# A change to a kernel

A Trainium2 kernel in Tile. Each change is traced through the code before it is run; then its result is given, and at the end why.

## The inputs

From the reference program:

~~~python
D_MODEL = 1024
BATCH = 1
SEQ = 512
DEPTH = 1
EPS = 1e-6
A_HEAD_DIM = 64
A_HEADS_PER_GROUP = 4
A_GROUPS = ((128, 1), (512, 4), (2048, 16))
A_HEADS = A_HEADS_PER_GROUP * len(A_GROUPS)
A_WIDTH = A_HEADS * A_HEAD_DIM
A_OUT = A_HEADS_PER_GROUP * A_HEAD_DIM
A_ROT_DIM = A_HEAD_DIM // 4
A_ROPE_THETA = 500000.0
B_HEADS = 8
B_NOPE = 64
B_ROPE = 32
B_QK = B_NOPE + B_ROPE
B_V = 64
B_Q_RANK = 512
B_KV_RANK = 256
B_ROPE_THETA = 10000.0
B_BLOCK = 128
B_OUT = B_HEADS * B_V
D_FF = 4 * D_MODEL
IN_A = 3 * A_WIDTH
IN_B = B_Q_RANK + B_KV_RANK + B_ROPE
IN_G = 2 * D_MODEL
IN_TOTAL = IN_A + IN_B + IN_G
CHUNK = 64
Q_BLOCK = 128
NEG_BIG = -1e30
EXP_CLIP = 60.0
D_MIX = D_MODEL
N_MIXERS = 4
GROUP_W = D_MIX // N_MIXERS
S5_CH = 16
S5_GROUPS = GROUP_W // S5_CH
S5_STATE = 64
S5_DT_MIN = 1e-3
S5_DT_MAX = 1e-1
HG_HEADS = 4
HG_DH = GROUP_W // HG_HEADS
FOX_HEADS = 4
FOX_DH = GROUP_W // FOX_HEADS
ML_HEADS = 4
ML_DH = GROUP_W // ML_HEADS
ML_CONV = 4
F32 = jnp.float32
def setup_inputs(seed=0):
    out = dict(first_inputs(seed))
    for name, value in second_inputs(seed + 1).items():
        if name != "x":
            out[name + "_2"] = value
    return out
def setup_inputs(seed=0):
    import zlib
    import numpy as np
    out = dict(_drawn_inputs(seed))
    spreads = {}
    factors = {'b_gate': 7.981,
     's5_lambda_re_2': 64.0,
     's5_c_re_2': 2.726,
     'mix_gain_2': 5.301,
     'ln_mix_pre_2': 3.481,
     'ln_mix_post_2': 4.694,
     'ln_ffn_pre_2': 4.369,
     'ln_ffn_post_2': 22.994,
     's5_b_re_2': 2.791,
     's5_b_im_2': 2.947,
     's5_c_im_2': 5.696}
    for name, (base, spread) in spreads.items():
        noise = np.random.default_rng([zlib.crc32(name.encode()), seed]).standard_normal(out[name].shape)
        drawn = base * np.exp(spread * noise) if base else spread * noise
        out[name] = jnp.asarray(drawn.astype(out[name].dtype))
    for name, factor in factors.items():
        out[name] = (out[name] * factor).astype(out[name].dtype)
    return out
~~~

## The kernel

This version passes the check below. Parts that the changes do not touch are left out, as marked.

~~~python
import math
from contextlib import ExitStack, contextmanager
import numpy as np
import concourse.bass as bass
import concourse.tile as tile
from concourse import mybir
from concourse._compat import with_exitstack
F32 = mybir.dt.float32
F32R = mybir.dt.float32r
BF16 = mybir.dt.bfloat16
U32 = mybir.dt.uint32
I32 = mybir.dt.int32
AF = mybir.ActivationFunctionType
OP = mybir.AluOpType
AX = mybir.AxisListType
D = 1024
T = 512
KD = D // 128
# ... lines 19 to 25 stand in the diff
    u = {}
    qkv = {"q": 0, "k": 768, "v": 1536}
    def rows(k0, n):
        return [128 * (k0 + i) for i in range(n)]
    for g in range(3):
        for nm in ("q", "k", "v"):
            c = list(range(qkv[nm] + 256 * g, qkv[nm] + 256 * g + 256))
            if nm == "v" and g == 0:
                c += list(range(3072, 3104))
            for h, (k0, n) in enumerate(TMK[len(c)]):
                u[f"A{nm}{g}", h] = ("w_in", rows(k0, n), c)
    for m in range(6):
        u["Bz", m] = ("w_in", rows(0, 8), list(range(2304 + 128 * m, 2432 + 128 * m)))
    heads = lambda hs, w, c0, n: [w * h + c0 + i for h in hs for i in range(n)]
    u["uqr"] = ("mla_w_uq", rows(0, 4), heads(range(8), 96, 64, 32))
    u["uv"] = ("mla_w_ukv", rows(0, 2), heads(range(8), 128, 64, 64))
    for p in range(4):
        u["uq", p] = ("mla_w_uq", rows(0, 4), heads((2 * p, 2 * p + 1), 96, 0, 64))
        u["uk", p] = ("mla_w_ukv", rows(0, 2), heads((2 * p, 2 * p + 1), 128, 0, 64))
    for m in range(16):
        u["G", m] = ("w_in", rows(0, 8), list(range(3104 + 128 * m, 3232 + 128 * m)))
    for q in range(2):
        u["oa", q] = ("w_o_a", rows(0, 2), list(range(512 * q, 512 * q + 512)))
    for q in range(4):
        u["ob", q] = ("w_o_b", rows(0, 4), list(range(256 * q, 256 * q + 256)))
    def output(nm, w, ks):
        for f in range(2):
            for i in range(0, len(ks), 2):
                u[nm, f, i // 2] = (w, [128 * k for k in ks[i:i + 2]], list(range(512 * f, 512 * f + 512)))
# ... lines 55 to 61 stand in the diff
                    u[(nm, g), k] = (w, rows(k0 + k, 1), list(range(D)))
    output("out", "w_out", range(8))
    for m in range(32):
        u["ff1", m] = ("w_ff1", rows(0, 8), list(range(128 * m, 128 * m + 128)))
    grouped("ff2", "w_ff2", FF1)
    for nm, c0 in (("s5u", 0), ("hq", 256), ("hf", 512), ("fq", 1280), ("fk", 1536), ("mq", 2052), ("mk", 2308)):
        for m in range(2):
            u[nm, m] = ("w_in_2", rows(0, 8), list(range(c0 + 128 * m, c0 + 128 * m + 128)))
    for nm, c0 in (("hi", 768), ("hg", 1024), ("fv", 1792), ("mv", 2564), ("mo", 2820)):
        c = list(range(c0, c0 + 256))
        if nm == "hi":
            c += list(range(2048, 2052)) + list(range(3076, 3084))
        for h, (k0, n) in enumerate(TMK[len(c)]):
            u[nm, h] = ("w_in_2", rows(k0, n), c)
    output("out2", "w_out_2", (0, 1, 2, 3, 6, 7, 4, 5))
    for m in range(22):
        u["gate", m] = ("w_ffn_gate_2", rows(0, 8), list(range(128 * m, 128 * m + 128)))
        u["up", m] = ("w_ffn_up_2", rows(0, 8), list(range(128 * m, 128 * m + 128)))
    grouped("down", "w_ffn_down_2", FF2)
    return u
UNITS = _units()
UOFF = {}
_o = 0
for _k, (_w, _r, _c) in UNITS.items():
    UOFF[_k] = _o
    _o += 128 * len(_r) * len(_c)
WTOTAL = _o
# ... lines 89 to 96 left out
GV = ("norm_mix_post", "norm_mlp_post", "ln_mix_post_2", "ln_ffn_post_2")
def _rope(tok, theta, rot):
    half = rot // 2
    f = np.float32
    inv = f(theta) ** (-(np.arange(half, dtype=f) * f(2.0) / f(rot)))
# ... lines 102 to 141 left out
def pack(inp):
    inp = {k: np.asarray(v) for k, v in inp.items()}
    inp = {k: (v[0] if k.endswith("_2") else v) for k, v in inp.items()}
    wp = np.empty(WTOTAL, np.float32)
    for k, (w, r, c) in UNITS.items():
        a = inp[w]
        o = UOFF[k]
        n = 128 * len(r) * len(c)
        c0 = c[0]
        cs = slice(c0, c0 + len(c)) if c == list(range(c0, c0 + len(c))) else c
        blk = np.stack([a[i:i + 128][:, cs] for i in r], 1)
        wp[o:o + n] = blk.reshape(-1)
    pv = np.zeros((128, NPV), np.float32)
    for k, (o, n) in PV.items():
        pv[:, o:o + n] = inp[k].reshape(n, 128).T
    xT = np.ascontiguousarray(inp["x"].reshape(T, KD, 128).transpose(2, 1, 0))
# ... lines 158 to 163 left out
    def gn(a):
        return a.reshape((8, 2) + a.shape[1:]).transpose((1, 2, 0) + tuple(range(3, a.ndim + 1))).reshape(
# ... lines 166 to 173 left out
    put("d", np.ascontiguousarray(inp["s5_d_2"].reshape(8, 32).T))
# ... lines 175 to 177 left out
    return {"xT": xT, "xt": np.ascontiguousarray(inp["x"].reshape(T, D)), "gv": gv, "wp": wp, "pv": pv, "cst": np.ascontiguousarray(cst), "p2": p2, "hm": _hmasks()}
@with_exitstack
def program(ctx: ExitStack, tc: tile.TileContext, A, out):
    nc = tc.nc
    PE, ACT, DVE, POOL = nc.tensor, nc.scalar, nc.vector, nc.gpsimd
    GLOBAL = {"xs": 16, "h": 8, "g": 18}
    WB = (3, 5)
    HEAD = 5
    cp = ctx.enter_context(tc.tile_pool(name="cst", bufs=1))
    wpool = ctx.enter_context(tc.tile_pool(name="w", bufs=1))
    gpool = ctx.enter_context(tc.tile_pool(name="glob", bufs=1))
    psum = ctx.enter_context(tc.tile_pool(name="ps", bufs=1, space=bass.MemoryType.PSUM))
    dram = ctx.enter_context(tc.tile_pool(name="scr", bufs=1, space=bass.MemoryType.DRAM))
    class CTX:
        pass
    @contextmanager
    def phase(name, **bufs):
        with ExitStack() as st:
            CTX.bufs = bufs
            for a, n in (("cp", "c"), ("sp", "s"), ("up", "u")):
                setattr(CTX, a, st.enter_context(tc.tile_pool(name=f"{n}_{name}", bufs=1, reuse_waits="tile")))
            yield
    def u(nm="u", dt=F32, tag="u"):
        if tag in GLOBAL:
            return gpool.tile([128, 512], dt, name=nm, tag=tag, bufs=GLOBAL[tag])
        return CTX.up.tile([128, 512], dt, name=nm, tag=tag, bufs=CTX.bufs[tag])
    def acc():
        return psum.tile([128, 512], F32, name="acc", tag="acc", bufs=4)
    def mps():
        return psum.tile([128, 512], F32, name="mps", tag="mps", bufs=2)
    def ops():
        return psum.tile([128, 512], F32, name="ops", tag="ops", bufs=2)
    def small(n, nm="s", bufs=8, p=128):
        return CTX.sp.tile([p, n], F32, name=nm, tag=f"s{nm}", bufs=bufs)
# ... lines 212 to 224 left out
    def wload(keys, pieces=1, between=None, eng=DVE):
        tiles = []
        for key in keys:
            _, r, c = UNITS[key]
            n = len(r) * len(c)
            new = lambda nm, dt, bufs: wpool.tile([128, 1024], dt, name=nm, tag=nm, bufs=bufs)[:, 0:n]
# ... lines 231 to 251 left out
    def wrows(nm, n, eng=DVE):
        return ktiles([wload([(nm, h)], eng=eng)[0] for h in range(len(TMK[n]))], 0, n)
    def mm3(ps, w, x, first, last):
        PE.matmul(ps, lhsT=w[0], rhs=x[0], start=first, stop=False)
        PE.matmul(ps, lhsT=w[0], rhs=x[1], start=False, stop=False)
        PE.matmul(ps, lhsT=w[1], rhs=x[0], start=False, stop=last)
    def split(src, scale=None, tag="u", nm="sp"):
        hi, lo = u(nm + "h", F32R, tag=tag), u(nm + "l", F32R, tag=tag)
        if scale is None:
            ACT.copy(hi, src)
            DVE.tensor_tensor(lo, src, hi.bitcast(F32), op=OP.subtract)
        else:
            ACT.activation(hi, src, AF.Copy, scale=scale)
            DVE.scalar_tensor_tensor(lo, src, scale, hi.bitcast(F32), op0=OP.mult, op1=OP.subtract)
        return hi, lo
# ... lines 267 to 269 left out
    HALF = (slice(0, 256), slice(256, 512))
    def lin(ps, w, xs, ts=ALL, ks=None):
# ... lines 272 to 274 left out
    def lin_fm(xs, keys, eng=DVE):
        ps = acc()
# ... lines 277 to 299 left out
    def layer(ms, keys, xs, sink, first=0, carry=None):
# ... lines 301 to 303 left out
        if head:
            before, pre = carry
            A, B = head[:(len(head) + 1) // 2], head[(len(head) + 1) // 2:]
            half = lambda i: (ops if i in spare else acc)()[:, 0:256]
            spare = (3, 4, 8, 9)
            with in_order(mybir.EngineType.PE):
                ps, ws = {}, {}
                def run(ms, h, hooks):
                    for m in ms:
                        if m not in ws:
                            ws[m] = wtile(keys(m))
                        ps[m, h] = half(len(ps))
                    woven([mm(ps[m, h], ws[m], k, HALF[h]) for k in range(n) for m in ms], hooks)
                def sinks(ms, h):
                    for m in ms:
                        sink(m, ps[m, h], HALF[h])
                def rows(h, *ms):
                    if pre.R:
                        pre.spread(h)
                        for a in ms:
                            sinks(a, h)
                hooks = {1 + 4 * b: [f] for b, f in enumerate(pre.turns(before, 1))}
                run(A, 0, {})
                if not pre.R:
                    sinks(A, 0)
                run(B, 0, {7: [lambda: rows(0, A)], **hooks})
                sinks(B, 0)
                run(B, 1, {8: [lambda: rows(1)]})
                if not pre.R:
                    sinks(B, 1)
                run(A, 1, {})
                sinks(head if pre.R else A, 1)
        for m in body:
            sink(m, lin_fm(xs, keys(m)), ALL)
    def by_token(ps, xs, ws, j, ks, n):
        t = slice(128 * j, 128 * j + 128)
        return [lambda k=k: mm3(ps, (xs[k][0][:, t], xs[k][1][:, t]), ws[k], k == 0, k == n - 1) for k in ks]
    def output(nm, xs, post, nxt, ahead=None, late=None):
        n = len(xs)
        post.gains()
        with in_order(mybir.EngineType.PE):
            for f in range(2):
                if f == 0 and ahead is not None:
# ... lines 347 to 352 left out
                for j in range(4):
                    ps = pss[j] if pss else acc()
                    turn = {3 + b: [t] for b, t in enumerate(nxt.turns(post, 0))} if f and j == 3 else {}
                    woven(by_token(ps, xs, ws, j, ks, n), turn)
                    post.sink(j, f, ps)
                    if f:
                        post.done(j, nxt)
    class Fill:
        def __init__(self, lag=1):
            self.plan, self.later = [], [None] * lag
        def __call__(self, n=1):
            for _ in range(n):
                f = None
                while self.plan:
# ... lines 367 to 370 left out
                    self.plan.pop(0)
                self.later.append(f)
                f = self.later.pop(0)
                if f is not None:
                    f()
    def lin_tm(ps, xs, pick, w, c0, n):
        K = len(xs)
        for k in range(K):
            wh, wl = w[k]
            xh, xl = pick(xs[k][0]), pick(xs[k][1])
            mm3(ps, (xh, xl), (wh[:, c0:c0 + n], wl[:, c0:c0 + n]), k == 0, k == K - 1)
    class SumSq:
        def __init__(self):
            self.t, self.seen, self.extra = None, set(), {}
        def add(self, src, ts=ALL, eng=None, keep=False):
            if self.t is None:
                self.t = gpool.tile([128, 512], F32, name="ss", tag="ss", bufs=2)
            n = (ts.start, ts.stop)
            if n == (0, T):
                if not self.seen:
                    self.seen = {(h.start, h.stop) for h in HALF}
                    ACT.activation(self.t, src, AF.Square)
                else:
                    for h in HALF:
                        self.add(src[:, h], h, eng)
            elif n not in self.seen:
                self.seen.add(n)
                ACT.activation(self.t[:, ts], src, AF.Square)
            else:
                s = gpool.tile([128, 256], F32, name="sq", tag="sq", bufs=2)
                ACT.activation(s, src, AF.Square)
                if keep:
                    self.extra.setdefault(ts.start, []).append(s)
                else:
                    (eng or DVE).tensor_tensor(self.t[:, ts], self.t[:, ts], s, op=OP.add)
        def sums(self, picks=None, ts=ALL):
            ps = mps()
            if picks is None:
                parts = []
                for h in HALF:
                    if ts.start <= h.start < ts.stop:
                        for t in (0, 128):
                            parts.append([self.t[:, h.start + t:h.start + t + 128]] +
                                         [e[:, t:t + 128] for e in self.extra.get(h.start, ())])
            else:
                parts = [[p(self.t)] for p in picks]
            for i, p in enumerate(parts):
                for n, a in enumerate(p):
                    PE.matmul(ps[0:a.shape[1], i:i + 1], lhsT=a, rhs=ones[:, 0:1], start=(n == 0),
                              stop=(n == len(p) - 1))
            return ps[:, 0:len(parts)]
# ... lines 422 to 424 left out
    def rsq(dst, src, n, pre=None):
        each(rsq_steps(dst, src, n, pre))
    def rsq_steps(dst, src, n, pre=None):
        m, c = dst.shape
        w = cp.tile([128, 64], F32, name="rsq", tag="rsq", bufs=3)
        x, y, t, d = (w[0:m, 16 * i:16 * i + c] for i in range(4))
        if pre is None:
            DVE.tensor_scalar(x, src, 1.0 / n, EPS, op0=OP.mult, op1=OP.add)
        else:
            for i in range(c):
                DVE.tensor_scalar(x[:, i:i + 1], src[:, i:i + 1], pre[1][:, i:i + 1], EPS, op0=OP.mult, op1=OP.add)
        yield
        DVE.tensor_scalar(d.bitcast(I32), x.bitcast(I32), -0.5, 1597463007.0, op0=OP.mult, op1=OP.add)
        DVE.tensor_scalar(y, x, -0.5, None, op0=OP.mult)
        yield
        for last in (False, False, True):
            if c > 4:
                DVE.tensor_tensor(t, d, d, op=OP.mult)
                yield
                DVE.tensor_tensor(t, t, y, op=OP.mult)
            else:
                for i in range(c):
                    e = slice(i, i + 1)
                    DVE.scalar_tensor_tensor(t[:, e], d[:, e], y[:, e], d[:, e], op0=OP.mult, op1=OP.mult)
            if last and pre is not None:
                DVE.tensor_tensor(d, d, pre[0], op=OP.mult)
            yield
            DVE.scalar_tensor_tensor(dst if last else d, t, 1.5, d, op0=OP.add, op1=OP.mult)
            yield
    def spread(r, n=4):
        ps = mps()
        for i in range(n):
            PE.matmul(ps[:, 128 * i:128 * i + 128], lhsT=r[:, i:i + 1].to_broadcast([128, 128]), rhs=ident,
                      start=True, stop=True)
        return ps
    class Post:
        def __init__(self, gk, old, new, tag):
            self.gk, self.old, self.new, self.tag = gk, old, new, tag
            self.ys = [[u("y", tag="h") for _ in range(2)] for _ in range(4)]
            small_ = lambda nm, n: cp.tile([128, n], F32, name=nm, tag=nm, bufs=2)
# ... lines 465 to 470 stand in the diff
            self.pre = pre, p2
        def gains(self):
            self.g = [u("gain", tag=self.tag) for _ in range(2)]
            for f in range(2):
                o = D * GV.index(self.gk) + 512 * f
                nc.sync.dma_start(out=self.g[f], in_=A["gv"][:, o:o + 512])
        def part(self, g, j, f, ps):
            y = self.ys[j][f]
            if g == 0:
# ... lines 480 to 485 stand in the diff
                DVE.tensor_tensor(y, ps, y, op=OP.add)
            src = y if part else ps
            square(src, self.ms[:, 2 * j + f:2 * j + f + 1])
            DVE.tensor_tensor(y, src, self.g[f], op=OP.mult)
        def load(self, j):
            self.hs[j] = gpool.tile([128, D], F32, name="hr", tag="hr", bufs=2)
            nc.sync.dma_start(out=self.hs[j], in_=self.old[128 * j:128 * j + 128])
        def done(self, j, nxt):
            self.load(j)
            if nxt is None:
                js = {1: (0, 1), 2: (2,), 3: (3,)}.get(j, ())
            else:
                js = {1: (0, 1), 3: (2, 3)}.get(j, ())
            if js:
                c = slice(js[0], js[-1] + 1)
                rsq(self.r[:, c], both(self.ms, c), 1, self.pre and tuple(p[:, c] for p in self.pre))
            for i in js:
                for f in range(2):
                    y = self.ys[i][f]
                    DVE.scalar_tensor_tensor(y, y, self.r[:, i:i + 1], self.hs[i][:, 512 * f:512 * f + 512],
                                             op0=OP.mult, op1=OP.add)
                    nc.sync.dma_start(out=self.new[128 * i:128 * i + 128, 512 * f:512 * f + 512], in_=y)
    def square(src, dst):
        junk = gpool.tile([128, 512], F32, name="junk", tag="junk", bufs=1)
        ACT.activation(junk, src, AF.Square, scale=D ** -0.5, accum_out=dst)
    def both(ms, c):
        t = cp.tile([128, 4], F32, name="msum", tag="msum", bufs=3)[:, 0:c.stop - c.start]
# ... lines 513 to 515 left out
    class Pre:
        def __init__(self, gk):
            self.gk = gk
            self.xs = [(u("xh", F32R, tag="xs"), u("xl", F32R, tag="xs")) for _ in range(KD)]
            self.ms = cp.tile([128, 8], F32, name="mspre", tag="mspre", bufs=2)
            self.r = cp.tile([128, 4], F32, name=f"r_{gk}")
            self.R = None
        def turns(self, post, h):
            def piece(b):
                tp = mps()
                for k in (2 * b, 2 * b + 1):
                    for j in (0, 1):
                        o = 256 * (k % 2) + 128 * j
                        PE.transpose(tp[:, o:o + 128], post.ys[2 * h + j][k // 4][:, 128 * (k % 4):128 * (k % 4) + 128],
                                     ident)
                for k in (2 * b, 2 * b + 1):
                    hi, lo = (x[:, HALF[h]] for x in self.xs[k])
                    src, g = tp[:, 256 * (k % 2):256 * (k % 2) + 256], pvc(self.gk, k)
                    ACT.activation(hi, src, AF.Copy, scale=g)
                    DVE.scalar_tensor_tensor(lo, src, g, hi.bitcast(F32), op0=OP.mult, op1=OP.subtract)
                if b == 3:
                    for j in (2 * h, 2 * h + 1):
                        for f in range(2):
                            square(post.ys[j][f], self.ms[:, 2 * j + f:2 * j + f + 1])
# ... lines 540 to 542 left out
        def spread(self, h):
            c = slice(2 * h, 2 * h + 2)
            rsq(self.r[:, c], both(self.ms, c), 1)
            ACT.copy(self.R[:, HALF[h]], spread(self.r[:, c], 2)[:, 0:256])
    def rope(X, tab, rot, eng):
        m, h = X.shape[0:2]
        half = rot // 2
        t = small(256, "rope", 2)[0:m]
        t1 = t[:, 0:h * rot].rearrange("p (h r) -> p h r", h=h)
        t2 = t[:, h * rot:2 * h * rot].rearrange("p (h r) -> p h r", h=h)
        b = lambda a: a[:, None, :].to_broadcast([m, h, a.shape[1]])
        eng.tensor_tensor(t1, X, b(tab[:, 0:rot]), op=OP.mult)
        eng.tensor_tensor(t2[:, :, 0:half], X[:, :, half:rot], b(tab[:, rot:rot + half]), op=OP.mult)
        eng.tensor_tensor(t2[:, :, half:rot], X[:, :, 0:half], b(tab[:, rot + half:2 * rot]), op=OP.mult)
        eng.tensor_tensor(X, t1, t2, op=OP.add)
    def tokpick(j):
        return lambda a: a[:, 128 * j:128 * j + 128]
    def mix1(new):
        H = [u("H", tag="h") for _ in range(KD)]
        ropes = CTX.cp.tile([128, nm_ - nr], F32, name="ropes")
        maskb = CTX.cp.tile([128, 768], BF16, name="maskb")
# ... lines 564 to 566 left out
        xs = []
        def inputs(p):
            for k in range(2 * p + 1, min(2 * p + 3, KD)) if p >= 0 else (0,):
                nc.sync.dma_start(out=H[k], in_=A["xT"][:, k, :])
                xs.append(split(H[k], pvc("norm_mix_pre", k), tag="xs", nm="x"))
# ... lines 572 to 574 left out
        nc.sync.dma_start(out=cst, in_=A["cst"][:, 0:nr])
        nc.sync.dma_start(out=ropes, in_=A["cst"][:, nr:nm_])
        POOL.tensor_copy(identb, ident)
        with tc.issue_after(last(mybir.EngineType.Pool)):
            nc.gpsimd.dma_start(out=maskb, in_=A["cst"][:, nm_:nm_ + 768])
        zp = [acc() for _ in range(NZ)]
        for k in range(KD):
            for m in range(NZ):
                mm3(zp[m], ws[m][k], xs[k], k == 0, k == KD - 1)
        zs, ssz = [], [SumSq(), SumSq()]
        def zsink(m, ps):
            sc = pvc("mla_q_norm", m) if m < 4 else pvc("mla_kv_norm", m - 4)
            zs.append(split(ps, sc, nm="z", tag="z"))
            ssz[m // 4].add(ps)
        msx = CTX.cp.tile([128, 8], F32, name="msx")
        with tc.issue_after(last(mybir.EngineType.Activation)):
            for j in range(4):
                xj = gpool.tile([128, D], F32, name="hr", tag="hr", bufs=2)
                nc.sync.dma_start(out=xj, in_=A["xt"][128 * j:128 * j + 128])
# ... lines 594 to 599 left out
        r_tm = CTX.cp.tile([128, 4], F32, name="r_tm")
        rsq(r_tm, both(msx, slice(0, 4)), 1)
        RX = u("RX")
        ACT.copy(RX, spread(r_tm))
# ... lines 604 to 608 left out
        rho = CTX.cp.tile([128, 8], F32, name="rho")
# ... lines 610 to 619 left out
        for m in range(8):
# ... lines 621 to 624 left out
            pa, pb = acc(), acc()
# ... lines 626 to 630 left out
            POOL.tensor_tensor(ta, ta, tb, op=OP.add)
            mix.append(split(ta, 0.5, tag="g", nm="mx"))
        po = Post("norm_mix_post", A["xt"], new, "u")
        pre = Pre("norm_mlp_pre")
        output("out", mix, po, pre)
        return po, pre
    def mixers1(xs, zs, r_tm, rho, RX, rp, maskb):
# ... lines 638 to 642 left out
        def gather_v(g):
            V = QKV[g]["v"] = []
            for b in range(5 if g == 0 else 4):
# ... lines 646 to 651 left out
                if g == 0:
                    lo, hi = max(128 * b - 64, 0), min(128 * b + 64, T)
# ... lines 654 to 767 left out
        class ItemA:
            def __init__(self, g, j0, e):
                self.g, self.j0, self.e = g, j0, e
                self.step = 2 if g else 1
                self.js = range(j0, j0 + self.step)
                self.nb = len(self.blocks(j0))
                self.W = sum(x[1] for x in self.blocks(j0))
            def blocks(self, j):
                if self.g:
                    return [(128 * j, 128, j)]
                lo, hi = max(128 * j - 64, 0), min(128 * j + 192, T)
# ... lines 779 to 782 left out
            def products(self):
                g, j0, W, step = self.g, self.j0, self.W, self.step
# ... lines 785 to 794 left out
                for jj, j in enumerate(self.js):
                    k0 = self.blocks(j)[0][0]
# ... lines 797 to 806 left out
            def softmax(self):
                g, j0, e, W, step, Sv = self.g, self.j0, self.e, self.W, self.step, self.Sv
# ... lines 809 to 836 left out
            def out(self):
                g, jp, e = self.g, self.j0 // 2, self.e
                if (g, jp) not in pos:
                    pos[g, jp] = ops()
                po = pos[g, jp].rearrange("p (j h d) -> p j h d", j=2, h=4)
                PTv = self.view(self.PT, self.nb)
                for jj, j in enumerate(self.js):
                    for a in range(2):
                        h = 2 * a + e
                        for b, (c0, w, v) in enumerate(self.blocks(j)):
                            PE.matmul(po[:, j % 2, h], lhsT=PTv[0:w, jj, a, b],
                                      rhs=QKV[g]["v"][v][0:w, 64 * h:64 * h + 64], start=(b == 0),
                                      stop=(b == self.nb - 1))
                if e and self.js[-1] % 2:
                    (ACT.copy if jp else DVE.tensor_copy)(OG[g, jp], pos[g, jp])
        def weights_a():
            half_unit = lambda nm: gpool.tile([128, 256], F32, name=nm, tag="sq", bufs=2)
            sn, cw = half_unit("sn")[:, 0:192], half_unit("cw")
            s5_ = sn.rearrange("p (o i g e) -> p o i g e", o=2, i=4, g=3)
            for o, pat in enumerate(("(i p) e -> p i e", "(p i) e -> p i e")):
                for g in range(3):
                    nc.sync.dma_start(out=s5_[:, o, :, g], in_=scr[g].rearrange(pat, i=4))
            sv = sn.rearrange("p (x g e) -> p x g e", x=8, g=3)
            M = cw[:, 0:32].rearrange("p (x h) -> p x h", x=8)
            w, w2 = (cw[:, c:c + 96].rearrange("p (x g h) -> p x g h", x=8, g=3) for c in (32, 128))
            DVE.tensor_tensor(M, sv[:, :, 0, 0:4], sv[:, :, 1, 0:4], op=OP.min)
            DVE.tensor_tensor(M, M, sv[:, :, 2, 0:4], op=OP.min)
            for g in range(3):
                DVE.tensor_tensor(w[:, :, g], M, sv[:, :, g, 0:4], op=OP.subtract)
            ACT.activation(w, w, AF.Exp)
            DVE.tensor_tensor(w2, w, sv[:, :, :, 4:8], op=OP.mult)
# ... lines 868 to 872 left out
            for (g, jp), o in OG.items():
                x = 4 * (g > 0) + 2 * jp
                ov = o.rearrange("p (j h d) -> p j h d", j=2, h=4)
                POOL.tensor_tensor(ov, ov, w[:, x:x + 2, g, :, None].to_broadcast([128, 2, 4, 64]), op=OP.mult)
        OA = []
        def combine_a():
            for a in range(2):
                ps = acc()
                for g in range(3):
                    for j in range(4):
                        dst = ps[:, 128 * j:128 * j + 128] if g == 0 else ps[:, j:T:4]
                        PE.matmul(dst, lhsT=OG[g, j // 2][:, 256 * (j % 2) + 128 * a:256 * (j % 2) + 128 * a + 128],
                                  rhs=ident, start=(g == 0 and j == 0), stop=(g == 2 and j == 3))
                OA.append(split(ps, nm="oa", tag="g"))
        OB, rls, last_pt = [], {}, [None]
        zero = CTX.cp.tile([128, 1], BF16, name="zero")
        POOL.memset(zero, 0.0)
        class ItemB:
            def __init__(self, p, i, e):
                self.p, self.i, self.e = p, i, e
            def scores(self):
# ... lines 894 to 896 left out
                S = acc()
# ... lines 898 to 907 left out
            def turn(self):
# ... lines 909 to 911 left out
                (ACT.copy if self.e else DVE.tensor_copy)(self.PT, tp)
            def out(self):
# ... lines 914 to 917 left out
                if i == 0:
                    pos["b", p] = ops()
                    PE.matmul(pos["b", p], lhsT=identb, rhs=zero.to_broadcast([128, 512]), start=True, stop=False)
                po = pos["b", p]
                for kt in range(4):
                    for f, PT in enumerate((last_pt[0], self.PT)):
                        h = 2 * p + f
                        PE.matmul(po[64 * f:64 * f + 64, 128 * i:128 * i + 128],
                                  lhsT=VB[kt][:, 64 * h:64 * h + 64], rhs=PT[:, 128 * kt:128 * kt + 128],
                                  start=False, stop=(i == 3 and kt == 3))
                if i == 3:
                    OB.append(split(po, nm="ob", tag="h"))
        hb = CTX.cp.tile([128, 16], F32, name="hb")
        DVE.tensor_scalar(hb, pvc("b_gate", 0, 16), 0.5, None, op0=OP.mult)
        gates = {}
        def gate(m, tag):
            w, ps = wtile([("G", m)]), acc()
            lin(ps, w, xs, ks=range(0, 4))
            yield
# ... lines 937 to 940 left out
            yield
        def mixed(gens, picks):
            for g in picks:
                yield next(gens[g])
            for g in gens:
                yield from g
# ... lines 947 to 959 left out
        for n in range(len(items) + 4):
            if n < len(items):
# ... lines 962 to 969 left out
                elif n % 2 == 0:
                    items[n].scores(items[n + 1])
                fill(fills[n] if n < 16 else 1 if n % 8 in (1, 3) or n >= 40 and n % 2 else 0)
            if n == 24:
                combine_a()
            lag = 1 if n < 16 else 2
            while turned < len(items) and turned <= n - lag:
                items[turned].turn()
                turned += 1
            while outed < turned and outed <= n - lag - 1:
                items[outed].out()
                outed += 1
                if outed == 16:
                    weights_a()
        fill(2)
        fill.plan.extend(gate(m, "g") for m in order[14:16])
# ... lines 986 to 992 stand in the diff
            ms = list(range(n0, n0 + n))
            todo = [x for m in ms[lead:] for x in tiles(m)]
            layer(todo, lambda key: [key], xs, sink, first=0 if g else HEAD, carry=carry)
            lead = 1 if g + 1 < len(sizes) else 0
            layer([x for m in range(n0 + n, n0 + n + lead) for x in tiles(m)], lambda key: [key], xs, sink)
            if g < len(between):
                with ExitStack() as st:
# ... lines 1000 to 1005 stand in the diff
                    ws = ktiles([wload([((nm, g), f, i)])[0] for i in range(n // 2)], 0, 512)
                    for j in range(4):
                        ps = acc()
                        woven(by_token(ps, hs, ws, j, range(n), n), {})
                        post.part(g, j, f, ps)
            else:
                post.gains()
                wk = [wload([((nm, g), k)])[0] for k in range(n)]
                ws = [ktiles(wk, 512 * f, 512) for f in range(2)]
                with in_order(mybir.EngineType.PE):
                    for j in range(4):
                        pss = acc(), acc()
                        steps = [by_token(pss[f], hs, ws[f], j, range(n), n) for f in range(2)]
                        if nxt is None and j == 3:
                            woven(steps[0], {})
                            post.sink(j, 0, pss[0], True)
                            woven(steps[1], {})
                            post.sink(j, 1, pss[1], True)
                        else:
                            turn = {3 + b: [t] for b, t in enumerate(nxt.turns(post, 0))} if j == 3 else {}
                            woven([st for pair in zip(*steps) for st in pair], turn)
                            for f in range(2):
                                post.sink(j, f, pss[f], True)
                        post.done(j, nxt)
            n0 += n
    def ffn1(carry, old, new, s5):
        r2 = cp.tile([128, 4], F32, name="r2f")
        pre = carry[1]
        hid = {}
        def sink(key, ps, ts):
            m = key[1]
            if m not in hid:
                hid[m] = u("hidh", F32R, tag="hid"), u("hidl", F32R, tag="hid")
            hi, lo = (t[:, ts] for t in hid[m])
            a = u("relu")[:, ts]
            ACT.activation(a, ps, AF.Relu)
            ACT.activation(hi, a, AF.Square)
            POOL.tensor_tensor(a, a, a, op=OP.mult)
            DVE.tensor_tensor(lo, a, hi.bitcast(F32), op=OP.subtract)
        def stats():
            DVE.tensor_scalar(r2, both(pre.ms, slice(0, 4)), EPS, None, op0=OP.add)
            DVE.reciprocal(r2, r2)
            po.scaled(r2)
# ... lines 1049 to 1051 left out
        po = Post("norm_mlp_post", old, new, "hid")
        nxt = Pre("ln_mix_pre_2")
        groups(FF1, lambda m: [("ff1", m)], pre.xs, sink, carry, "ff2", hid, po, nxt,
               [lambda: (stats(), step(maps[0])()), step(*maps), step(maps[1]), s5.tables])
        return po, nxt
    def cmul(re, im, ar, ai, br, bi, t, eng=POOL):
        eng.tensor_tensor(t[0], ar, br, op=OP.mult)
        eng.tensor_tensor(t[1], ai, bi, op=OP.mult)
        eng.tensor_tensor(re, t[0], t[1], op=OP.subtract)
# ... lines 1061 to 1063 left out
    class S5:
        def scalars(self):
            n5 = P2OFF["gb"][0]
            self.p2 = p2 = CTX.cp.tile([128, n5], F32, name="p2")
            nc.scalar.dma_start(out=p2, in_=A["p2"][:, 0:n5])
# ... lines 1069 to 1071 left out
            sc = CTX.cp.tile([128, 32, 8], F32, name="s5s")
# ... lines 1073 to 1086 left out
            for q, dst in ((0.25, uph[0]), (0.0, uph[1])):
                DVE.tensor_scalar(w0, ang, 1.0 / (2 * math.pi), q, op0=OP.mult, op1=OP.add)
                DVE.tensor_scalar(w0, w0, MAGIC, None, op0=OP.add)
                DVE.tensor_scalar(w0, w0, MAGIC, None, op0=OP.subtract)
# ... lines 1091 to 1118 left out
            DVE.tensor_tensor(w0, w0, w1, op=OP.subtract)
            DVE.tensor_tensor(cf[1], w0, den, op=OP.mult)
            self.b3 = lambda a, hb=None: (a if hb is None else a[:, 4 * hb:4 * hb + 4])[:, :, None].to_broadcast(
                [128, 8 if hb is None else 4, 16])
# ... lines 1123 to 1133 left out
        def maps(self, hb):
            pw, tq, b3 = self.pw, self.tq, self.b3
            h4 = slice(4 * hb, 4 * hb + 4)
# ... lines 1137 to 1139 left out
            for t in VP + CP + [C0]:
                POOL.memset(t, 0.0)
            def pad(dst, i, src, neg=False):
                d = dst.rearrange("p (b i e q) -> p b i e q", b=4, i=4, e=2)
                for e in range(2):
                    r = slice(64 * e, 64 * e + 64)
                    POOL.tensor_scalar(d[r, :, i, e, :], src[r], -1.0 if neg else 1.0, 0.0, op0=OP.mult, op1=OP.add)
# ... lines 1147 to 1196 left out
        def tables(self):
# ... lines 1198 to 1207 left out
            ts = [u("s5u", tag="s5") for _ in range(2)]
# ... lines 1209 to 1218 left out
    def mix2(carry, old, new, s5):
# ... lines 1220 to 1235 left out
        pre = carry[1]
        pre.rows()
        xs, rt, RX = pre.xs, pre.r, pre.R
        first = {}
# ... lines 1240 to 1248 left out
        layer([(nm, m) for nm in ("s5u", "hf", "hq") for m in range(2)], lambda key: [key], xs, first_sink,
              first=HEAD, carry=carry)
        rh = CTX.cp.tile([128, 4], F32, name="rh2")
        DVE.tensor_scalar(rh, rt, 0.5, None, op0=OP.mult)
        with in_order(mybir.EngineType.PE):
            Y, NC, ahead = mixers2(xs, rt, rh, RX, first, s5, p2, pc, wglu, causal, hm, again)
        po, nxt = Post("ln_mix_post_2", old, new, "u"), Pre("ln_ffn_pre_2")
        output("out2", Y, po, nxt, ahead, lambda: NC.end(1))
        return po, nxt
    def mixers2(xs, rt, rh, RX, first, s5, p2, pc, wglu, causal, hm, again):
        def fm(nm, m, sink, eng=DVE):
# ... lines 1260 to 1265 left out
        def tm(nm, sink, n=256, eng=DVE):
# ... lines 1267 to 1278 left out
        def two(nm, tag="u"):
            ts = [u(nm, tag=tag), u(nm, tag=tag)]
# ... lines 1281 to 1352 left out
        def s5_end(r):
# ... lines 1354 to 1357 left out
            for m in range(2):
                DVE.tensor_tensor(ya[m], ya[m], RA, op=OP.mult)
                hi, lo = u("yah", F32R, tag="g"), u("yal", F32R, tag="g")
# ... lines 1361 to 1419 left out
        _, HV = two("hv", "g")
# ... lines 1421 to 1474 left out
        def conv(half, lst):
            def sink(m, ps):
# ... lines 1477 to 1500 left out
        def fox_sink(nm):
            r1, r2, sg, sc = {"fq": (64, 96, 1.0, 0.125), "fk": (96, 64, -1.0, 1.0)}[nm]
            def sink(m, ps):
# ... lines 1504 to 1523 left out
        def s256_scores():
            ts = {}
# ... lines 1526 to 1543 left out
        def s128_scores():
            ts = []
# ... lines 1546 to 1615 left out
        class Headnorm:
            def __init__(self, O, mul, extra, gi, nm):
                self.O, self.mul, self.extra, self.gi = O, mul, extra, gi
                self.res = [(u(nm + "h", F32R), u(nm + "l", F32R)) for _ in range(2)]
            def part(self, i):
                O = self.O[i]
# ... lines 1622 to 1626 left out
                if self.extra is not None:
                    sv = ssq.rearrange("p (j h) -> p j h", j=2)
# ... lines 1629 to 1634 left out
            def end(self, i):
# ... lines 1636 to 1640 left out
                for a in range(2):
                    g = pvc("mix_gain_2", self.gi + a)
                    hi, lo = (x[:, HALF[i]] for x in self.res[a])
# ... lines 1644 to 1652 left out
        def d_scores(h, ncm, blocks, ST):
            m, e = h // 2, h % 2
            rr = slice(64 * e, 64 * e + 64)
            for i in blocks:
                t0, n = 128 * i, T - 128 * i
# ... lines 1658 to 1724 left out
        with tc.issue_after(sets.ins):
# ... lines 1726 to 1729 left out
            parts = [coarse(m) for m in range(2)]
            next(parts[0])
            each(parts[0])
            next(parts[1])
            gates_log()
            with tc.issue_after(last(mybir.EngineType.DVE)):
                X1 = s5_in(1)
                each(parts[1])
# ... lines 1738 to 1755 left out
        po = [ops(), ops()]
        reg = lambda j, h: po[j // 2][:, 256 * (j % 2) + 64 * h:256 * (j % 2) + 64 * h + 64]
# ... lines 1758 to 1770 left out
        for li, L in enumerate((1, 2, 4, 8, 16, 32)):
# ... lines 1772 to 1778 left out
        HO, _ = two("ho", "h")
        for i in range(2):
            for j in (2 * i, 2 * i + 1):
                for h in range(4):
                    m, e = h // 2, h % 2
                    cd = slice(256 * m + 64 * j, 256 * m + 64 * j + 64)
# ... lines 1785 to 1787 left out
            (ACT.copy if i else DVE.tensor_copy)(HO[i], po[i])
# ... lines 1789 to 1791 left out
        MO, _ = two("mo")
        ST, dpo = {}, {}
        half = CTX.cp.tile([128, 4], F32, name="half")
        POOL.memset(half, 0.5)
        ncm = d_rows(0)
        fill(1)
        for n in range(5):
# ... lines 1799 to 1807 left out
            if n:
                if n % 2:
                    dpo = [ops(), ops()]
# ... lines 1811 to 1817 left out
        ND = Headnorm(MO, lambda o, i: DVE.scalar_tensor_tensor(o, SOt[i], 1.0, o, op0=OP.add, op1=OP.mult),
                      half, 6, "yd")
# ... lines 1820 to 1823 left out
        def out_ahead():
            ws, pss = ahead
            ws += ktiles([wload([("out2", 0, i)])[0] for i in range(4)], 0, 512)
            for j in range(4):
                pss.append(acc())
                for ks in ((0, 1, 2), (3, 4, 5)):
                    woven(by_token(pss[j], Y, ws, j, ks, 8), {})
                    yield
        items = [(i, h) for i in (0, 1, 3, 2) for h in range(4)]
        P, PT, cpo, cfl = {}, {}, {}, {}
        for n in range(len(items) + 4):
            if n < len(items):
                c_scores(*items[n], P, cfl)
            elif n == len(items):
# ... lines 1838 to 1856 left out
        while plan:
            fill(1)
        return Y, NC, ahead
    def ffn2(carry, old, new):
        pre = carry[1]
        pre.rows()
        R = pre.R
        hid, sil = {}, {}
        def sink(key, ps, ts):
            nm, m = key
            if nm == "gate":
                if m not in sil:
                    sil[m] = u("sil")
                a = sil[m][:, ts]
# ... lines 1871 to 1886 stand in the diff
    s5 = S5()
    with phase("f1", u=3, hid=14, s5=6):
# ... lines 1889 to 1895 stand in the diff
    from concourse.bass_utils import run_bass_kernel_spmd
    arrays = pack(inputs)
    nc = bacc.Bacc("TRN2", target_bir_lowering=False, num_devices=1)
    aps = {n: nc.dram_tensor(f"in_{n}_dram", a.shape, mybir.dt.from_np(a.dtype), kind="ExternalInput").ap()
           for n, a in arrays.items()}
    o = nc.dram_tensor("out_0_dram", (T, D), F32, kind="ExternalOutput").ap()
    with tile.TileContext(nc, schedule_with_timeline_sim=True) as tc:
        program(tc, aps, o)
    r = run_bass_kernel_spmd(nc, [{f"in_{n}_dram": a for n, a in arrays.items()}], core_ids=[0])
    got = r.results[0]["out_0_dram"]
    return np.ascontiguousarray(got.reshape(1, T, D))
~~~

## The check

Each version is built for the chip and then run in the instruction-level simulator with its race detector on. The run must end, and the outputs must be finite and agree with the reference within bounds. A version can fail by a data race, a semaphore race, a deadlock, NaN or inf, wrong values, a read of memory that it has not written, or a refusal by the build. The simulator fills memory that was never written with NaN and refuses most reads of bytes that still belong to an earlier tile. Tile gives a tile its slot at its first write; tiles of one tag take their slots in the order in which the code first writes them, while other ready work may be reordered; a deadlock over slots is found when the kernel is built. The race detector takes semaphore waits and drains, with what follows from them, as order. Queue order serves between TensorE's matmuls and transposes, except in the row-tile case below; on another engine it does not order a compute instruction's write after an earlier compute instruction's read, whatever the distance. It also counts as data races, when nothing orders them, two engines on one PSUM bank and 32-partition quadrant, reads included; two matmuls from different row tiles of one tiling mode into one bank and quadrant; and two Pool instructions in which different Q7 cores both read or both write the same 16 partitions, the cores being counted from each operand's start partition. A wait on an engine's compute instruction covers its earlier compute instructions. Most reads of SBUF or PSUM bytes last written under another tensor's name are refused, padding included.

## Change 1, to the kernel above

~~~diff
--- before.py
+++ after.py
@@ -19,7 +19,8 @@
 EPS = 1e-6
 NEG = -1e30
 FF1 = (6, 6, 6, 6, 4, 4)
-FF2 = (8, 6, 4, 4)
+FF2 = (2, 4, 4, 4, 4, 4)
+SEVEN = {"down": range(1, 5)}
 TMK = {256: ((0, 4), (4, 4)), 268: ((0, 3), (3, 3), (6, 2)), 288: ((0, 3), (3, 3), (6, 2)),
        384: ((0, 2), (2, 2)), 512: ((0, 2),)}
 def _units():
@@ -55,7 +56,12 @@
     def grouped(nm, w, sizes):
         for g, n in enumerate(sizes):
             k0 = sum(sizes[:g])
-            if g + 1 < len(sizes):
+            if g in SEVEN.get(nm, ()):
+                for r in range(2):
+                    for f in range(2):
+                        u[(nm, g), r, f] = (w, [128 * (k0 + r + 2 * i) for i in range(2)],
+                                            list(range(512 * f, 512 * f + 512)))
+            elif g + 1 < len(sizes):
                 output((nm, g), w, range(k0, k0 + n))
             else:
                 for k in range(n):
@@ -465,6 +471,7 @@
             self.ms, self.r = small_("mspost", 8), small_("rpost", 4)
             self.pre = None
             self.hs = {}
+            self.s1, self.p7 = {}, {}
         def scaled(self, pre):
             p2 = cp.tile([128, 4], F32, name="rpost2", tag="rpost2", bufs=2)
             DVE.tensor_tensor(p2, pre, pre, op=OP.mult)
@@ -480,6 +487,34 @@
                 ACT.copy(y, ps)
             else:
                 DVE.tensor_tensor(y, ps, y, op=OP.add)
+        def seven(self, i, j, ps):
+            (y11, y12), (y21, y22) = self.ys[j], self.ys[j + 2]
+            more = lambda y, s: POOL.tensor_tensor(y, y, s, op=OP.add)
+            plus = lambda d, s: DVE.tensor_tensor(d, ps, s, op=OP.add)
+            if i == 1:
+                s = self.s1[j] = u("sv", tag="g")
+                ACT.copy(s, ps)
+                more(y11, s)
+            elif i == 2:
+                plus(y11, y11)
+            elif i == 7:
+                self.p7[j] = ps
+            elif i == 6:
+                v, w = self.s1[j], u("sw", tag="g")
+                plus(v, v)
+                DVE.tensor_tensor(w, self.p7[j], v, op=OP.add)
+                more(y12, v)
+                more(y21, w)
+                more(y22, w)
+            elif i == 4:
+                plus(y21, y21)
+            elif i == 5:
+                s = u("sv", tag="g")
+                ACT.copy(s, ps)
+                more(y22, s)
+                more(y12, s)
+            else:
+                plus(y12, y12)
         def sink(self, j, f, ps, part=False):
             y = self.ys[j][f]
             if part:
@@ -986,7 +1021,73 @@
         while fill.plan:
             fill()
         return gates, OA, OB
-    def groups(sizes, tiles, xs, sink, carry, nm, hid, post, nxt, between=()):
+    class Pairs:
+        def __init__(self, nm, sizes):
+            self.a, self.n, self.first, self.ops, m = {}, {}, {}, {}, 0
+            self.of = {}
+            for g, n in enumerate(sizes):
+                if g in SEVEN[nm]:
+                    self.of.update({m + i: (g, i // 2) for i in range(n)})
+                m += n
+        def add(self, m, a, ts):
+            if m not in self.of:
+                return False
+            p = self.of[m]
+            self.a.setdefault(p, {})[m] = a
+            self.n[p] = self.n.get(p, 0) + ts.stop - ts.start
+            if self.n[p] == 2 * T:
+                a = self.a.pop(p)
+                self.pair(p, *(a[m] for m in sorted(a)))
+            return True
+        def pair(self, p, a, b):
+            t0, t1 = HALF
+            x, y = u("sx"), u("sy")
+            POOL.tensor_tensor(x[:, t0], a[:, t1], b[:, t1], op=OP.add)
+            POOL.tensor_tensor(x[:, t1], x[:, t0], a[:, t0], op=OP.subtract)
+            POOL.tensor_tensor(y[:, t0], a[:, t0], a[:, t1], op=OP.subtract)
+            POOL.tensor_tensor(y[:, t1], b[:, t0], x[:, t1], op=OP.subtract)
+            if p[1] == 0:
+                self.first[p[0]] = u("a0h", F32R, tag="g"), u("a0l", F32R, tag="g")
+            a0 = tuple(t[:, HALF[p[1]]] for t in self.first[p[0]])
+            ACT.copy(a0[0], a[:, t0])
+            DVE.tensor_tensor(a0[1], a[:, t0], a0[0].bitcast(F32), op=OP.subtract)
+            bs, xs, ys = (split(t, tag="g", nm="pr") for t in (b, x, y))
+            half = lambda s, t: tuple(v[:, t] for v in s)
+            self.ops[p] = {1: a0, 2: half(bs, t0), 4: half(bs, t1), 5: half(xs, t0), 6: half(xs, t1),
+                           7: half(ys, t0), 3: half(ys, t1)}
+    def seven(nm, g, pairs, post):
+        W = {}
+        for r, f in ((0, 0), (1, 0), (1, 1), (0, 1)):
+            W[r, f] = CTX.up.tile([128, 1024], F32, name="wq", tag="wq", bufs=4)
+            o = UOFF[(nm, g), r, f]
+            nc.sync.dma_start(out=W[r, f], in_=A["wp"][o:o + 128 * 1024].rearrange("(p n) -> p n", p=128))
+        A0, B0, B1, t = W[0, 0], W[1, 0], W[1, 1], W[0, 1]
+        def parts(raw):
+            hi, lo = (wpool.tile([128, 1024], F32R, name=n, tag=n, bufs=WB[1]) for n in ("whi", "wlo"))
+            ACT.copy(hi, raw)
+            DVE.tensor_tensor(lo, raw, hi.bitcast(F32), op=OP.subtract)
+            return [(hi[:, 512 * i:512 * i + 512], lo[:, 512 * i:512 * i + 512]) for i in range(2)]
+        def weights():
+            yield 1, parts(A0)
+            yield 2, parts(B0)
+            POOL.tensor_tensor(t, B1, t, op=OP.subtract)
+            yield 7, parts(t)
+            POOL.tensor_tensor(t, t, A0, op=OP.add)
+            yield 6, parts(t)
+            POOL.tensor_tensor(B0, B0, t, op=OP.subtract)
+            POOL.tensor_tensor(t, B1, t, op=OP.subtract)
+            yield 4, parts(B0)
+            yield 5, parts(t)
+            yield 3, parts(B1)
+        for i, w in weights():
+            for j in range(2):
+                ps = ops() if i == 7 else acc()
+                for k in range(2):
+                    xh, xl = pairs.ops[g, k][i]
+                    c = slice(128 * j, 128 * j + 128)
+                    mm3(ps, (xh[:, c], xl[:, c]), w[k], k == 0, k == 1)
+                post.seven(i, j, ps)
+    def groups(sizes, tiles, xs, sink, carry, nm, hid, post, nxt, between=(), pairs=None):
         n0 = 0
         lead = 0
         for g, n in enumerate(sizes):
@@ -1000,6 +1101,10 @@
                     for e in (mybir.EngineType.Pool, mybir.EngineType.DVE, mybir.EngineType.Activation):
                         st.enter_context(tc.issue_after(last(e)))
                     between[g]()
+            if g in SEVEN.get(nm, ()):
+                seven(nm, g, pairs, post)
+                n0 += n
+                continue
             hs = [hid[m] for m in ms]
             if g + 1 < len(sizes):
                 for f in range(2):
@@ -1871,16 +1976,18 @@
                 DVE.tensor_tensor(a, ps, R[:, ts], op=OP.mult)
                 ACT.activation(a, a, AF.Silu)
                 return
+            a = sil[m][:, ts]
+            DVE.tensor_tensor(a, a, ps, op=OP.mult)
+            if pairs.add(m, sil[m], ts):
+                return
             if m not in hid:
                 hid[m] = u("hidh", F32R, tag="g"), u("hidl", F32R, tag="g")
             hi, lo = (t[:, ts] for t in hid[m])
-            a = sil[m][:, ts]
-            DVE.tensor_tensor(a, a, ps, op=OP.mult)
             ACT.copy(hi, a)
             DVE.tensor_tensor(lo, a, hi.bitcast(F32), op=OP.subtract)
-        po = Post("ln_ffn_post_2", old, new, "u")
+        po, pairs = Post("ln_ffn_post_2", old, new, "u"), Pairs("down", FF2)
         groups(FF2, lambda m: [("gate", m), ("up", m)], pre.xs, sink, carry, "down", hid, po, None,
-               [lambda: po.scaled(pre.r)])
+               [lambda: po.scaled(pre.r)], pairs)
     hd = [dram.tile([T, D], F32, name=f"hd{i}") for i in range(3)]
     with phase("m1", u=10, z=12):
         carry = mix1(hd[0])
@@ -1889,7 +1996,7 @@
         carry = ffn1(carry, hd[0], hd[1], s5)
     with phase("m2", u=20):
         carry = mix2(carry, hd[1], hd[2], s5)
-    with phase("f2", u=6):
+    with phase("f2", u=8):
         ffn2(carry, hd[2], out)
 def kernel(**inputs):
     import concourse.bacc as bacc
~~~

### Trace

1. Hunks in order.
 - `FF2` becomes (2,4,4,4,4,4); `SEVEN` names groups 1 to 4 of "down".
 - `_units` gives those groups four units keyed (r, f).
 - `Post` gains `s1`, `p7` and `seven`, touching `ys` (tag "h"), "g" tiles and PSUM.
 - `Pairs` and the function `seven` are new: tags "u", "g", "wq" (4 of [128,1024]), "whi"/"wlo", `acc`, `ops`.
 - `groups` branches to `seven` with `continue`.
 - The `ffn2` sink multiplies before `pairs.add`.
 - Phase f2 takes u=8, up from 6.

2. Do the units cover the weight matrix? The sizes sum to 22, matching `range(22)`. For group 1, k0=2: r=0 holds row blocks 2 and 4, r=1 holds 3 and 5, each by f columns 512f to 512f+511. `pack` stacks [128,2,512], so 128·1024 words per unit. `seven` reads `128 * 1024` from `UOFF` as "(p n) -> p n", so column half k is row block k0+r+2k. `ff2` meets `SEVEN.get(nm, ())` = () and is unchanged.

3. Do operands and weights pair up? `of` sends m=2,3 to (1,0) and m=4,5 to (1,1), so a is block k0+2k and b is k0+2k+1. This agrees with r=0 and r=1. With A11=a[t0], A12=b[t0], A21=a[t1], A22=b[t1]: x holds S1=A21+A22 and S2=S1−A11; y holds S3=A11−A21 and S4=A12−S2. The `ops` dictionary gives 1:A11, 2:A12, 4:A22, 5:S1, 6:S2, 7:S3, 3:S4.

4. Weight values through the generator: `t` = B22−B12 at 7; adding A0 gives T2=B22−B12+B11 at 6. B0 becomes B21−T2 at 4, and t becomes B22−T2=B12−B11 at 5; B1=B22 serves 3. The in-place writes come after the matching `parts` in code. Pool overwrites bytes ACT and DVE read, and those are tracked tile accesses that Tile orders.

5. Output sums: y11 gets P1+P2. At i=6, v=P1+P6 and w=v+P7; y12 gets v, y21 and y22 get w. Then y21 gets P4 with its sign already turned by B21−T2, y22 and y12 get P5, y12 gets P3. Expanding C12: A11B11 + S2T2 + S1T1 + S4B22 is the Winograd form of A11B12+A12B22. Signs agree. Tokens: j=0,1 use `ys[j]` for t0 and `ys[j+2]` for t1, while `c` cuts 128 columns from a 256-column half. All eight `ys` are first written by `part` with g=0 (`ACT.copy(y, ps)`), before any `seven`.

6. Pair completion: each up call adds 512 through `ALL`, so the second m reaches 2·T=1024 and `pair` runs once. Group 0 (m=0,1) is absent from `of`, so the half-width calls of the head go to `hid`. The gate path returns earlier, and `sil[m]` is fully multiplied before `pair` reads it.

7. Does the shorter first layer upset the head? `todo` is now four tiles with first=5. The slice making head and body is left out; `A, B` from four are two and two. PSUM indices: A h0 0,1 (acc); B h0 2 acc, 3 ops; B h1 4 ops, 5 acc; A h1 6,7 acc. acc 6 and 7 reuse slots 0 and 1, whose sinks came in hook 7 of `run(B, 0, ...)`. That run still has 16 steps, so hooks 1,5,9,13 and 7 all fall inside. ops uses two of two. No cycle follows.

8. Can tag "g" (18) run short? In code order, group 0 holds 4. A SEVEN group holds 2 for a0 plus 6 per pair, 14. At i=1 two "sv" make 16. For g=4 the lead m=18 is not in `of`, so hid18 takes 2 beforehand: 14+2+2=18, exactly full. At i=6 a0 is dead: 12+2+2+2 "sw" = 18. At i=5 the first sv and sw are dead, so the new sv fits. The last group needs 8. Each allocation finds a slot once earlier code has finished, so order by first write cannot lock.

9. Tag "u": `R`, sil of a, sil of b, x and y make 5, and a lead sil overlaps across `seven`; gains add two in the last group. Eight suffice. "wq" allocates four per group, all dead at that group's end. `ops` at i=7 takes two, held in `p7` until i=6 reads both; nothing else takes ops meanwhile. `acc` tiles are drained one by one.

10. Space: f2's own pool grows by 16 KiB for wq and 4 KiB for u, to 32 KiB; phase m2 already carries 20 u tiles, 40 KiB, plus more under the same globals. For "whi" and "wlo", the tag names inside `wload` stand in left-out lines; the sharing of slots cannot be read, though `WB[1]` is used as its buffer count. The total cannot be formed.

11. Engine rules: the Trainium skill's PSUM page says GpSimd cannot touch PSUM. Every Pool operand here (x, y, a, b, W, `ys`, s, v, w) is SBUF. Each DVE add has one PSUM input: `plus` has `ps`, and w has `p7[j]` with v in SBUF. `F32R` halves are written by ACT and DVE as `split` does. Pool operands all start at partition 0, so each core keeps its own lanes.

12. PSUM groups: `mm3` starts at k=0 into a fresh whole-bank tile and stops at k=1; no second group shares the bank. As that page has it, the first matmul clears the bank's bits, so the sums start clean. Two live tiles have separate banks, so DVE reading `p7` meets no matmul.

13. Unwritten reads: a0 halves are written by their own pair, HALF[p[1]], and read as that half only. x[t1] reads x[t0], written just before; y[t1] reads x[t1]. All four W come by DMA before use. Python names: `ops` inside `seven` is the PSUM function, while `Pairs.ops` is an attribute; `continue` follows `n0 += n`, and `lead` is set earlier.

14. Precision: Winograd adds a few fp32 roundings over hi/lo splits that keep both parts. Cancellation grows the error by a small factor, with only four groups taking this route.

15. Weighing: no fault was followed to an end. The riskiest access is the "sv" allocation in group 4, at 18 of 18 slots; it closes because hid18 is the only extra pair. What remains is the unseen weight tag names and the bounds. The forecast is a pass.

Verdict before the run: it passes the check (chance of passing: 82 in 100).

### Result

The version passed the check. It also gave the right result on a Trainium2 chip.

## Why change 1 passed

A near version deadlocked:

~~~text
DeadlockException: Deadlock detected!
Tile hr_13568 (needed by I-13569, InstDMACopy from kernel.py::527) is waiting for a slot of tag 'hr' (without tag= or offset=, a tile's tag is its name) of pool 'glob' (bufs=2); all of that tag's slots are held by hr_13447, hr_13495.
Tile whi_13396 (needed by I-13399, InstTensorCopy from kernel.py::248) is waiting for a slot of tag 'whi' (without tag= or offset=, a tile's tag is its name) of pool 'w' (bufs=5); all of that tag's slots are held by whi_13366, whi_13372, whi_13378, whi_13384, whi_13390.
If the tiles on a line above must be live at the same time, raise bufs= for their tag or give some of them another tag.
[cut]
~~~

From that version to this one (the hunks that bear on the fault; 10 others are left out):

~~~diff
--- before.py
+++ after.py
@@ -20,6 +20,6 @@
 NEG = -1e30
 FF1 = (6, 6, 6, 6, 4, 4)
-FF2 = (4, 4, 4, 4, 6)
-SEVEN = ("down",)
+FF2 = (2, 4, 4, 4, 4, 4)
+SEVEN = {"down": range(1, 5)}
 TMK = {256: ((0, 4), (4, 4)), 268: ((0, 3), (3, 3), (6, 2)), 288: ((0, 3), (3, 3), (6, 2)),
        384: ((0, 2), (2, 2)), 512: ((0, 2),)}
~~~

The place that the near version broke is the last group of `groups`. There `wk = [wload([((nm, g), k)])[0] for k in range(n)]` loads one unit per k, `rows(k0 + k, 1)` by `D` columns, so each fills a whole [128, 1024] tile. Every token block j multiplies by all of them, so all n stay live until j = 3. With `WB = (3, 5)`, tag `whi` has five slots. `FF2 = (2, 4, 4, 4, 4, 4)` gives n = 4, which fits; the earlier `(8, 6, 4, 4)` also ended in 4.

The near version ended in 6: `FF2 = (4, 4, 4, 4, 6)`. Its message matches. `whi_13366` to `whi_13390` hold the five slots, and `whi_13396` is the sixth. Block j = 0 needs the sixth, and no slot frees before j = 3. The `hr` line likely follows from this: loads for j = 0 and 1 fill `bufs=2`, and their readers wait on the sums.

The rule, that a sixth live tile cannot take one of five slots, comes from the code and the message. Inside `seven`, `parts` makes one pair at a time and its tiles die after their product, so five suffice there. Tag "g" also just fits: 18 of 18 in group 4.

The trace in hindsight. The Winograd sums, the pairing, and the "g" count of step 8 (14 + 2 + 2 at `yield 1`, then 12 + 2 + 2 + 2) recount correctly and carry the forecast. The gap is the slot count that the near version broke: the last group's live `whi` tiles, n against `WB[1]`, were never counted. Step 10 names the tags and stops at the left-out lines of `wload`, and step 9 counts other tags. The message settles that doubt: tag `whi` of pool `w` has `bufs=5`. The pass also settles the unformed space total of step 10, the head of step 7, which rested on a left-out slice, and the precision estimate of step 14.

To carry over. When a change regroups a contraction, compare the size of the group that loads all its weights before the first product with the slots of the weight tag; here that is the last entry of `FF2` against `WB[1]`.
